# A change to a kernel

A Trainium2 kernel in raw Bass for eight cores. Each change is traced through the code before it is run; then its result is given, and at the end why.

## The inputs

From the reference program:

~~~python
D_MODEL = 1024
BATCH = 8
SEQ = 2048
DEPTH = 2
GRID_W = 64
CTX_LEN = 256
N_MIXERS = 2
EPS = 1e-6
CHUNK = 128
A_GROUPS = 8
A_WIDTH = 2 * D_MODEL
A_GW = A_WIDTH // A_GROUPS
HEAD_DIM = 64
B_Q_HEADS = D_MODEL // HEAD_DIM
B_KV_HEADS = 4
B_GROUP = B_Q_HEADS // B_KV_HEADS
Q_DIM = B_Q_HEADS * HEAD_DIM
KV_DIM = B_KV_HEADS * HEAD_DIM
WINDOW = 128
BLOCK = 128
ROPE_BASE = 10000.0
ROPE_PAIRS_AXIS = HEAD_DIM // 4
N_EXPERTS = 16
N_EXPERT_GROUPS = 4
EXPERTS_PER_GROUP = N_EXPERTS // N_EXPERT_GROUPS
TOP_K = 2
D_EXPERT = D_MODEL // 2
def setup_inputs(seed: int = 0) -> dict:
    key = jax.random.key(seed)
    ks = jax.random.split(key, 24)
    n_a = (DEPTH + N_MIXERS - 1) // N_MIXERS
    n_b = DEPTH // N_MIXERS
    nrm = jax.random.normal
    f32 = jnp.float32
    d = D_MODEL
    return {
        'x': nrm(ks[0], (BATCH, SEQ, d), f32),
        'c': nrm(ks[1], (BATCH, d), f32),
        'ctx': nrm(ks[2], (BATCH, CTX_LEN, d), f32),
        'c_ctx': nrm(ks[3], (d,), f32),
        'ada_w': nrm(ks[4], (DEPTH, d, 6 * d), f32) * (0.3 * d ** -0.5),
        'ada_b': nrm(ks[5], (DEPTH, 6 * d), f32) * 0.02,
        'norm1_g': 1.0 + 0.02 * nrm(ks[6], (DEPTH, d), f32),
        'norm2_g': 1.0 + 0.02 * nrm(ks[7], (DEPTH, d), f32),
        'a_w_in': nrm(ks[8], (n_a, d, 2 * A_WIDTH), f32) * d ** -0.5,
        'a_g_v': 1.0 + 0.02 * nrm(ks[9], (n_a, A_WIDTH), f32),
        'a_w_s': nrm(ks[10], (n_a, A_GROUPS, CHUNK, CHUNK), f32) * CHUNK ** -0.5,
        'a_b_s': nrm(ks[11], (n_a, A_GROUPS, CHUNK), f32) * 0.02,
        'a_w_out': nrm(ks[12], (n_a, A_WIDTH, d), f32) * A_WIDTH ** -0.5,
        'b_w_qkv': nrm(ks[13], (n_b, d, Q_DIM + 2 * KV_DIM), f32) * d ** -0.5,
        'b_sink': nrm(ks[14], (n_b, B_Q_HEADS), f32),
        'b_w_o': nrm(ks[15], (n_b, Q_DIM, d), f32) * Q_DIM ** -0.5,
        'router_w': nrm(ks[16], (d, N_EXPERTS), f32) * d ** -0.5,
        'router_b': nrm(ks[17], (N_EXPERTS,), f32) * 0.01,
        'moe_w_gate': nrm(ks[18], (DEPTH, N_EXPERTS, d, D_EXPERT), f32) * d ** -0.5,
        'moe_w_up': nrm(ks[19], (DEPTH, N_EXPERTS, d, D_EXPERT), f32) * d ** -0.5,
        'moe_w_down': nrm(ks[20], (DEPTH, N_EXPERTS, D_EXPERT, d), f32) * D_EXPERT ** -0.5,
        'final_g': 1.0 + 0.02 * nrm(ks[21], (d,), f32),
    }
~~~

## The kernel

This version passes the check below. Parts that the changes do not touch are left out, as marked.

~~~python
import numpy as np
import concourse.bass as bass
import concourse.mybir as mybir
from concourse.bass_utils import run_bass_kernel_spmd
F32 = mybir.dt.float32
BF16 = mybir.dt.bfloat16
AF = mybir.ActivationFunctionType
ALU = mybir.AluOpType
AX = mybir.AxisListType
D = 1024
NCTX = 256
NX = 2048
NT0 = 18
EPS = 1e-6
NE = 16
# ... lines 16 to 20 left out
GBC_OFF = 229376 - 12288
SM_OFF = GBC_OFF + 8192
SB_END = GBC_OFF
# ... lines 24 to 27 left out
class Ev:
    def __init__(self, nc, name, known):
        self.sem = nc.alloc_semaphore(name)
        self.known = known.setdefault(name, {})
        self.n = 0
    def up(self, inst, key):
        self.n += 1
        self.known[key] = self.n
        inst.then_inc(self.sem, 1)
    def landed(self, inst, key):
        self.n += 16
        self.known[key] = self.n
        inst.then_inc(self.sem, 16)
    def at(self, key):
        return self.known.get(key, 1)
class Region:
    def __init__(self, nc, lo, hi, tag):
        self.nc, self.lo, self.hi, self.cur, self.tag = nc, lo, hi, lo, tag
    def t(self, name, shape, dtype):
        nbytes = _DT_SIZE[dtype]
        for s in shape[1:]:
            nbytes *= s
        nbytes = (nbytes + 31) // 32 * 32
        assert self.cur + nbytes <= self.hi, (self.tag, name, self.cur + nbytes - self.hi)
        h = self.nc.alloc_sbuf_tensor_at("%s_%s" % (self.tag, name), list(shape), dtype, offset=self.cur)
        self.cur += nbytes
        return h
# ... lines 55 to 58 left out
def emit_program(known):
    nc = bass.Bass("TRN2", target_bir_lowering=False)
    C = Ctx()
    C.nc, C.known = nc, known
    def din(name, shape):
        return nc.dram_tensor(name, list(shape), F32, kind="ExternalInput").ap()
    I = Ctx()
# ... lines 66 to 82 left out
    I.wexp = [din("wexp%d" % l, [NE * 128, EW]) for l in range(2)]
    I.nrow = din("nrow", [2, D])
    I.ctab = din("ctab", [128, 400])
    I.cbf = din("cbf", [128, 384])
# ... lines 87 to 90 left out
    C.I = I
    C.out = nc.dram_tensor("out", [NX, D], F32, kind="ExternalOutput").ap()
    C.h2d = nc.dram_tensor("h2d", [NT0 * 128, D], BF16, kind="Internal").ap()
    C.xd = nc.dram_tensor("xd", [NT0 * 128, D], F32, kind="Internal").ap()
    C.yd = nc.dram_tensor("yd", [51 * 128, D], F32, kind="Internal").ap()
    C.msc = nc.dram_tensor("msc", [2, 2, 6 * D], F32, kind="Internal").ap()
    C.x_sb = nc.alloc_sbuf_tensor_at("x_sb", [128, NT0, D], F32, offset=X_OFF)
    C.hT = nc.alloc_sbuf_tensor_at("hT", [128, 8, 2304], BF16, offset=HT_OFF)
    C.gbc = nc.alloc_sbuf_tensor_at("gbc", [128, 2, D], F32, offset=GBC_OFF)
    sm = Region(nc, SM_OFF, 229376, "sm")
    C.cols = sm.t("cols", [128, 2, 4, 8, 2], F32)
    C.ident_f = sm.t("ident_f", [128, 128], F32)
    C.ident_b = sm.t("ident_b", [128, 128], BF16)
    C.rb = sm.t("rb", [128, NE], F32)
    C.ncol = sm.t("ncol", [128, 2, 2, 8], F32)
    C.ps = [nc.alloc_psum_tensor("ps%d" % i, [128, 512], F32) for i in range(8)]
    C.dve_step = Ev(nc, "dve_step", known)
    C.act_step = Ev(nc, "act_step", known)
    C.pool_step = Ev(nc, "pool_step", known)
    C.M = MoeEvents(nc, known)
# ... lines 111 to 122 left out
def load_gate_bc(C, e, ev, layer, gi, who, slot):
    vec = 2 if gi == 0 else 5
    src = C.msc[layer, who:who + 1, vec * 1024:(vec + 1) * 1024]
    ev.landed(e.dma_start(out=C.gbc[:, slot, :], in_=src.partition_broadcast(128)), (layer, gi, who))
def ps_bf16(C, b):
    return C.ps[b][:].bitcast(BF16)
def stage_adaln(C):
    nc, I, K = C.nc, C.I, C.known
    R = Region(nc, TMP_OFF, SB_END, "pa")
# ... lines 132 to 146 left out
    with nc.Block() as block:
        @block.sync
        def _(e):
# ... lines 150 to 153 left out
            for layer in range(2):
                e.wait_ge(m_done.sem, m_done.at((layer, 11)))
                msc_out.landed(e.dma_start(out=C.msc[layer], in_=m_sb[:]), layer)
# ... lines 157 to 159 left out
                for vi, vec in enumerate((0, 1, 3, 4)):
                    for who in range(2):
                        cols_in.landed(e.dma_start(
                            out=C.cols[:, layer, vi, :, who],
                            in_=C.msc[layer, who, vec * 1024:(vec + 1) * 1024].rearrange("(k p) -> p k", p=128),
                            allow_slow_non_contiguous=True), (layer, vi, who))
        @block.gpsimd
        def _(e):
            self_step(C.pool_step, e, e.memset(C.ident_f[:], 1.0), "ones")
            ident.up(e.affine_select(out=C.ident_f[:], in_=C.ident_f[:], pattern=[[-1, 128]],
                                     compare_op=ALU.is_equal, fill=0.0, base=0, channel_multiplier=1), 0)
# ... lines 171 to 191 left out
        def _(e):
# ... lines 193 to 205 left out
            for layer in range(2):
                for vi, wn in ((1, 0), (3, 1)):
                    for who in range(2):
                        e.scalar_tensor_tensor(
                            out=C.cols[:, layer, vi, :, who], in0=C.cols[:, layer, vi, :, who], scalar=1.0,
                            in1=C.ncol[:, layer, wn, :], op0=ALU.add, op1=ALU.mult)
def affine_evac(C, e, use_act, ev, key, dst, tok0, pt, layer, which, who):
    sh_v, gm_v = (0, 1) if which == 0 else (2, 3)
    for k in range(8):
        gm = C.cols[:, layer, gm_v, k, who:who + 1]
        sh = C.cols[:, layer, sh_v, k, who:who + 1]
        src = pt[:, k * 128:(k + 1) * 128]
        if use_act:
            i = e.activation(out=dst[:, k, tok0:tok0 + 128], in_=src, func=AF.Identity, scale=gm, bias=sh)
        else:
            i = e.tensor_scalar(out=dst[:, k, tok0:tok0 + 128], in0=src, scalar1=gm, scalar2=sh, op0=ALU.mult, op1=ALU.add)
    ev.up(i, key)
GROUPS = [[0, 1, 2, 3], [4, 5, 6, 7], [8, 9, 10, 11], [12, 13, 14, 15], [16, 17]]
def stage_gmlp(C):
    nc, I, K = C.nc, C.I, C.known
    R = Region(nc, TMP_OFF, SB_END, "pb")
# ... lines 227 to 232 left out
    junk = R.t("junk", [128, D], BF16)
# ... lines 234 to 244 left out
    gbc_in = Ev(nc, "b_gbc_in", K)
# ... lines 246 to 269 left out
    with nc.Block() as block:
        @block.sync
        def _(e):
            load_gate_bc(C, e, gbc_in, 0, 0, 0, 0)
            load_gate_bc(C, e, gbc_in, 0, 0, 1, 1)
            for t in tiles:
                src = I.ctx[t * 128:(t + 1) * 128, :] if t < 2 else I.x[(t - 2) * 128:(t - 1) * 128, :]
                if t >= 4:
                    e.wait_ge(xn_done.sem, xn_done.at(t - 4))
                x_in[t % 4].landed(e.dma_start(out=C.x_sb[:, t, :], in_=src), t)
# ... lines 280 to 355 left out
        def _(e):
            e.wait_ge(consts.sem, consts.at(0))
            for gi, g in enumerate(GROUPS):
                N = 128 * len(g)
                for ii, t in enumerate(g):
# ... lines 361 to 363 left out
                    self_step(C.act_step, e, e.activation(out=junk[:], in_=C.x_sb[:, t, :], func=AF.Square, accum_out=ssall[:, ii:ii + 1]), ("b", t))
# ... lines 365 to 385 left out
                for ii, t in enumerate(g):
                    for hf in range(2):
                        self_step(C.act_step, e, e.activation(out=junk[:], in_=vraw[:, ii, hf * 1024:(hf + 1) * 1024],
# ... lines 389 to 393 left out
        def _(e):
            e.memset(ones1[:], 1.0)
            self_step(C.dve_step, e, e.memset(eps[:], EPS), "b_eps")
            consts.up(e.drain(), 0)
            for gi, g in enumerate(GROUPS):
# ... lines 399 to 404 left out
                for ii, t in enumerate(g):
# ... lines 406 to 408 left out
                    xn_done.up(e.tensor_scalar(out=xn[t % 2][:], in0=C.x_sb[:, t, :], scalar1=rstd[:, ii:ii + 1], scalar2=None, op0=ALU.mult), t)
# ... lines 410 to 423 left out
                if gi == 0:
                    e.wait_ge(small_in.sem, small_in.at(2))
                    e.wait_ge(gbc_in.sem, gbc_in.at((0, 0, 1)))
                for ii, t in enumerate(g):
                    who = 1 if t < 2 else 0
                    vn_done.up(e.scalar_tensor_tensor(out=vraw[:, ii, :], in0=vraw[:, ii, :], scalar=rstdv[:, ii:ii + 1], in1=gv[:],
                                                      op0=ALU.mult, op1=ALU.mult), t)
                    if t >= 2:
                        e.wait_ge(out_mm.sem, out_mm.at((t - 2, 1)))
                    for b4 in range(4):
                        e.wait_ge(sp_mm.sem, sp_mm.at((t, b4)))
                        pm = 4 + (sp_mm.at((t, b4)) - 1) % 2
                        prod.up(e.tensor_tensor(
                            out=prodT[t % 2][:, 4 * b4:4 * b4 + 4, :], in0=C.ps[pm][:, :].rearrange("p (a n) -> p a n", a=4),
                            in1=uT[:, 4 * b4:4 * b4 + 4, ii * 128:(ii + 1) * 128], op=ALU.mult), (t, b4))
                    for half in range(2):
                        e.wait_ge(out_mm.sem, out_mm.at((t, half)))
                        if t >= 2:
                            e.wait_ge(x_done.sem, x_done.at(t - 2))
                        y_done.up(e.tensor_tensor(
                            out=tmpf[t % 2][:, half * 512:(half + 1) * 512], in0=C.ps[6 + half][:, :],
                            in1=C.gbc[:, who, half * 512:(half + 1) * 512], op=ALU.mult), (t, half))
                    e.wait_ge(y_done.sem, y_done.at((t, 1)))
                    x_done.up(e.tensor_tensor(out=C.x_sb[:, t, :], in0=C.x_sb[:, t, :], in1=tmpf[t % 2][:], op=ALU.add), t)
def norm_stats_act(C, e, tag, tiles, junk, ssall, rstd, eps, zeroed, ss_x):
    e.wait_ge(zeroed.sem, zeroed.at(0))
    for i, t in enumerate(tiles):
# ... lines 451 to 460 stand in the diff
def moe_consts():
    p = np.arange(128)
    tab = np.zeros((128, 400), np.float32)
    tab[:, 0:16] = 16 - np.arange(16)
    tab[:, 16:20] = 4 - np.arange(4)
    tab[:, 20:38] = np.concatenate([[-1], np.arange(1, 18) * 128])
    tab[:, 38:89] = np.arange(51)
    tab[:, 89:345] = (np.arange(16)[None, :] < np.arange(16)[:, None]).astype(np.float32).reshape(1, 256)
    tab[:, 345] = p
    tab[:, 346] = p + 1
    tab[:, 347:365] = np.arange(18)
    tab[:, 381:387] = RUN * np.arange(1, 7)
    tab[:, 387:397] = S * np.arange(1, 11)
    bft = np.zeros((128, 384), np.float32)
    bft[:, 0:128] = (p[:, None] < p[None, :])
    bft[:, 128:256] = p[None, :]
    bft[:, 256:384] = 1.0
    return tab, bft
def expert_rows(gate, up, down):
    g = gate.reshape(NE, 8, 128, DE).transpose(0, 2, 1, 3).reshape(NE * 128, 8 * DE)
# ... lines 481 to 487 stand in the diff
    def step(inst, key):
        C.dve_step.up(inst, (tag, key))
        e.wait_ge(C.dve_step.sem, C.dve_step.at((tag, key)))
    def wide(a, n=NE):
        return a.unsqueeze(2).to_broadcast([128, T, n])
    def over_t(a, n):
        return a.unsqueeze(1).to_broadcast([128, T, n])
    s_all, sb, q = Q.s_all[:, 0:T, :], Q.sb[:, 0:T, :], Q.q[:, 0:T, :]
    oh = [Q.oh1[:, 0:T, :], Q.oh2[:, 0:T, :]]
    m = Q.m[:, 0:T]
    sb4 = sb.rearrange("p t (g i) -> p (t g) i", i=4)
    gs, g1 = Q.gsc[:, 0:G4], Q.g1[:, 0:G4]
    gs3 = gs.rearrange("p (t g) -> p t g", g=4)
    g13 = g1.rearrange("p (t g) -> p t g", g=4)
    cexp, cgrp, thr, iv = C.ctab[:, 0:16], C.ctab[:, 16:20], C.ctab[:, 20:38], C.ctab[:, 38:38 + nv]
    tri = C.ctab[:, 89:345].rearrange("p (a b) -> p a b", a=16)
    step(e.tensor_tensor(out=sb, in0=s_all, in1=C.rb[:].unsqueeze(1).to_broadcast([128, T, NE]), op=ALU.add), 0)
# ... lines 505 to 507 left out
    step(e.drain(), 1)
    step(e.tensor_reduce(out=gs, in_=Q.t6[:, 0:G4, :], axis=AX.X, op=ALU.max), 2)
    step(e.tensor_reduce(out=m, in_=gs3, axis=AX.X, op=ALU.max), 3)
    step(e.tensor_tensor(out=g13, in0=gs3, in1=wide(m, 4), op=ALU.is_ge), 4)
    step(e.tensor_tensor(out=g13, in0=g13, in1=over_t(cgrp, 4), op=ALU.mult), 5)
    step(e.tensor_reduce(out=m, in_=g13, axis=AX.X, op=ALU.max), 6)
    step(e.tensor_tensor(out=g13, in0=g13, in1=wide(m, 4), op=ALU.is_equal), 7)
    step(e.tensor_scalar(out=g1, in0=g1, scalar1=1e30, scalar2=-1e30, op0=ALU.mult, op1=ALU.add), 8)
    step(e.tensor_tensor(out=sb4, in0=sb4, in1=g1.unsqueeze(2).to_broadcast([128, G4, 4]), op=ALU.add), 9)
    for n in range(2):
        step(e.tensor_reduce(out=m, in_=sb, axis=AX.X, op=ALU.max), (n, 0))
        step(e.tensor_tensor(out=q, in0=sb, in1=wide(m), op=ALU.is_ge), (n, 1))
        step(e.tensor_tensor(out=q, in0=q, in1=over_t(cexp, NE), op=ALU.mult), (n, 2))
        step(e.tensor_reduce(out=m, in_=q, axis=AX.X, op=ALU.max), (n, 3))
        step(e.tensor_tensor(out=oh[n], in0=q, in1=wide(m), op=ALU.is_equal), (n, 4))
        if n == 0:
            step(e.scalar_tensor_tensor(out=sb, in0=oh[0], scalar=-3e30, in1=sb, op0=ALU.mult, op1=ALU.add), (n, 5))
    gates_ready.up(e.tensor_tensor(out=Q.ohb[:, 0:T, :], in0=oh[0], in1=oh[1], op=ALU.add), (layer, "oh"))
    for n in range(2):
        step(e.tensor_tensor(out=q, in0=oh[n], in1=s_all, op=ALU.mult), ("w", n))
        step(e.tensor_reduce(out=Q.gate[:, n, 0:T], in_=q, axis=AX.X, op=ALU.add), ("ws", n))
    step(e.tensor_tensor(out=m, in0=Q.gate[:, 0, 0:T], in1=Q.gate[:, 1, 0:T], op=ALU.add), "den")
    step(e.reciprocal(out=m, in_=m), "rec")
    step(e.tensor_tensor(out=Q.gate[:, :, 0:T], in0=Q.gate[:, :, 0:T], in1=m.unsqueeze(1).to_broadcast([128, 2, T]), op=ALU.mult), "gate")
    e.wait_ge(rank_mm.sem, rank_mm.at(layer))
    tot = C.ps[4][:, T * NE:(T + 1) * NE]
    step(e.tensor_tensor(out=Q.cnt[:], in0=tot.unsqueeze(2).to_broadcast([128, NE, 18]),
                         in1=thr.unsqueeze(1).to_broadcast([128, NE, 18]), op=ALU.is_gt), "cnt")
    step(e.tensor_reduce(out=Q.vis[:], in_=Q.cnt[:], axis=AX.X, op=ALU.add), "vis")
    step(e.tensor_tensor(out=Q.cnt[:, :, 0:16], in0=tri, in1=Q.vis[:].unsqueeze(1).to_broadcast([128, NE, NE]), op=ALU.mult), "tri")
    step(e.tensor_reduce(out=Q.base[:], in_=Q.cnt[:, :, 0:16], axis=AX.X, op=ALU.add), "base")
# ... lines 539 to 563 stand in the diff
        return a.unsqueeze(1).to_broadcast([128, nv, n])
    def by_col(a, n=NE):
        return a.unsqueeze(2).to_broadcast([128, nv, n])
    step(e.tensor_tensor(out=ve, in0=by_visit(Q.vis[:]), in1=by_col(iv), op=ALU.is_le), "ve")
    step(e.tensor_reduce(out=w, in_=ve, axis=AX.X, op=ALU.add), "ev")
    step(e.tensor_tensor(out=ve, in0=by_visit(Q.base1[:]), in1=by_col(iv), op=ALU.is_le), "b0")
    step(e.tensor_tensor(out=ve, in0=ve, in1=by_visit(Q.base1[:]), op=ALU.mult), "b1")
    step(e.tensor_reduce(out=bst, in_=ve, axis=AX.X, op=ALU.max), "bst")
    step(e.tensor_tensor(out=q2, in0=iv, in1=bst, op=ALU.subtract), "qv")
    step(e.tensor_tensor(out=ve[:, :, 0:6], in0=by_col(q2, 6), in1=by_visit(C.ctab[:, 381:387], 6), op=ALU.is_ge), "r0")
    step(e.tensor_reduce(out=run, in_=ve[:, :, 0:6], axis=AX.X, op=ALU.add), "r1")
    step(e.scalar_tensor_tensor(out=q2, in0=run, scalar=-float(RUN), in1=q2, op0=ALU.mult, op1=ALU.add), "r2")
    step(e.tensor_tensor(out=run, in0=iv, in1=q2, op=ALU.subtract), "rs")
    step(e.tensor_scalar(out=q2, in0=q2, scalar1=0.5, scalar2=None, op0=ALU.is_lt), "start")
    step(e.tensor_tensor(out=ve[:, :, 0:10], in0=by_col(run, 10), in1=by_visit(C.ctab[:, 387:397], 10), op=ALU.is_ge), "s0")
    step(e.tensor_reduce(out=w2, in_=ve[:, :, 0:10], axis=AX.X, op=ALU.add), "s1")
    step(e.scalar_tensor_tensor(out=w2, in0=w2, scalar=-float(S), in1=run, op0=ALU.mult, op1=ALU.add), "s2")
    step(e.tensor_scalar(out=bst, in0=w, scalar1=float(KEPT) - 0.5, scalar2=None, op0=ALU.is_lt), "kept")
    step(e.scalar_tensor_tensor(out=run, in0=w, scalar=float(S), in1=w2, op0=ALU.add, op1=ALU.subtract), "k0")
    step(e.tensor_tensor(out=run, in0=run, in1=bst, op=ALU.mult), "k1")
    step(e.tensor_tensor(out=w2, in0=w2, in1=run, op=ALU.add), "slot")
    step(e.tensor_scalar(out=Q.slotoff[:, 0:nv], in0=Q.slot[0:1, 0:nv], scalar1=float(EW), scalar2=None, op0=ALU.mult), "slotoff")
    step(e.tensor_tensor(out=bst, in0=bst, in1=q2, op=ALU.mult), "l0")
# ... lines 587 to 593 stand in the diff
    step(e.tensor_scalar(out=Q.gid[:, 0:nv], in0=Q.tk[:, 0:nv], scalar1=-1.0, scalar2=0.0, op0=ALU.add, op1=ALU.max), "gid")
    tables.up(e.drain(), layer)
def number(e, name, cell, high):
    r = e.alloc_register(name)
    e.reg_load(r, cell)
    return r, e.snap(r, donate=True, min_val=0, max_val=high)
class MoeEvents:
    def __init__(self, nc, K):
        self.gbc_in = Ev(nc, "c_gbc_in", K)
        self.const_in = Ev(nc, "c_const_in", K)
        self.tab_in = Ev(nc, "c_tab_in", K)
        self.affine = Ev(nc, "c_affine", K)
        self.zeroed = Ev(nc, "c_zeroed", K)
        self.ss_x = Ev(nc, "c_ss_x", K)
        self.scaled = Ev(nc, "c_scaled", K)
        self.h_pool = Ev(nc, "c_h_pool", K)
        self.h_dve = Ev(nc, "c_h_dve", K)
        self.h_out = [Ev(nc, "c_h_out%d" % i, K) for i in range(3)]
        self.tr_mm = Ev(nc, "c_tr_mm", K)
        self.tr_act = Ev(nc, "c_tr_act", K)
        self.logits = Ev(nc, "c_logits", K)
        self.scores = Ev(nc, "c_scores", K)
# ... lines 616 to 621 stand in the diff
        self.x_out = Ev(nc, "c_x_out", K)
        self.x_in = [Ev(nc, "c_x_in%d" % i, K) for i in range(2)]
        self.rows_in = [Ev(nc, "c_rows_in%d" % i, K) for i in range(RING)]
        self.row_tr = Ev(nc, "c_row_tr", K)
        self.hT_done = Ev(nc, "c_hT_done", K)
        self.gate_mm = Ev(nc, "c_gate_mm", K)
        self.up_mm = Ev(nc, "c_up_mm", K)
        self.silu = Ev(nc, "c_silu", K)
        self.a_done = Ev(nc, "c_a_done", K)
        self.a_tr = Ev(nc, "c_a_tr", K)
        self.aT_done = Ev(nc, "c_aT_done", K)
        self.down_mm = Ev(nc, "c_down_mm", K)
        self.y_act = Ev(nc, "c_y_act", K)
        self.y_dve = Ev(nc, "c_y_dve", K)
        self.y_out = [Ev(nc, "c_y_out%d" % i, K) for i in range(2)]
        self.y_in = [Ev(nc, "c_y_in%d" % i, K) for i in range(2)]
        self.y_first = Ev(nc, "c_y_first", K)
        self.y_sum = Ev(nc, "c_y_sum", K)
        self.x_add = Ev(nc, "c_x_add", K)
def stage_moe(C, layer):
    nc, I, E = C.nc, C.I, C.M
    tiles = list(range(NT0)) if layer == 0 else list(range(2, NT0))
    T, t0 = len(tiles), tiles[0]
# ... lines 645 to 650 stand in the diff
    ring = R.t("ring", [128, RING, D], BF16)
    Q = Ctx()
    C.ctab = R.t("ctab", [128, 400], F32)
    C.cbf = R.t("cbf", [128, 384], BF16)
    wr = R.t("wr", [128, 8, NE], BF16)
    eps = R.t("eps", [128, 1], F32)
    ssall = R.t("ssall", [128, NT0], F32)
    rstd = R.t("rstd", [128, NT0], F32)
    Q.gid = R.t("gid", [128, 51], I32)
    Q.lidx = R.t("lidx", [128, 51], I32)
    Q.slotoff = R.t("slotoff", [1, 51], I32)
    Q.gate = R.t("gate", [128, 2, NT0], F32)
    Q.posi = R.t("posi", [128, 2, NT0], I32)
    V = Region(nc, R.cur, GBC_OFF, "pcv%d" % layer)
    hTv = [V.t("hTv%d" % i, [128, D], BF16) for i in range(2)]
# ... lines 666 to 673 stand in the diff
    Q.g1 = W.t("g1", [128, NT0 * 4], F32)
    Q.m = W.t("m", [128, NT0], F32)
    Q.ohb = W.t("ohb", [128, NT0, NE], BF16)
    Q.cnt = W.t("cnt", [128, NE, 18], F32)
    Q.vis, Q.base, Q.base1 = (W.t(name, [128, NE], F32) for name in ("vis", "base", "base1"))
    Q.pos = W.t("pos", [128, 2, NT0], F32)
    Q.ti = W.t("ti", [128, 2, NT0], I32)
    Q.vf = W.t("vf", [128, 2, NT0], F32)
    Q.rf = W.t("rf", [128, 2, NT0], F32)
# ... lines 683 to 691 stand in the diff
    tmpf = [P.t("tmpf%d" % i, [128, D], F32) for i in range(2)]
    P = slot_region(4, "pcm")
    Q.rr = [P.t("rr%d" % i, [128, NT0, 128], BF16) for i in range(2)]
# ... lines 695 to 700 stand in the diff
    def who(t):
        return 1 if t < 2 else 0
    with nc.Block() as block:
        @block.sync
        def _(e):
            for w in whos:
                E.const_in.landed(e.dma_start(out=bcs[w][:], in_=C.msc[layer, w:w + 1, 3 * D:4 * D].partition_broadcast(128)), (layer, "s", w))
# ... lines 708 to 716 stand in the diff
                e.wait_ge(h_ev[i].sem, h_ev[i].at((layer, t)))
                E.h_out[i % 3].landed(e.dma_start(out=C.h2d[t * 128:(t + 1) * 128, :], in_=hrow[i % 3][:]), (layer, t))
            for v in range(nv):
                e.wait_ge(E.y_act.sem, E.y_act.at((layer, v)))
# ... lines 721 to 726 stand in the diff
        @block.gpsimd
        def _(e):
            if layer == 0:
# ... lines 730 to 739 stand in the diff
                    continue
                e.wait_ge(E.scaled.sem, E.scaled.at((layer, t)))
                if i >= 3:
# ... lines 743 to 752 stand in the diff
                    e.wait_ge(E.down_mm.sem, E.down_mm.at((layer, v - S + RUN - 1, 1)))
                if v >= RING:
                    e.wait_ge(E.row_tr.sem, E.row_tr.at((layer, v - RING)))
# ... lines 756 to 765 stand in the diff
            for i in range(T + 1):
                if i < T:
                    if i >= 2:
                        e.wait_ge(E.x_add.sem, E.x_add.at((layer, tiles[i - 2])))
                    for n in range(2):
                        E.y_in[i % 2].landed(e.indirect_dma_start(
                            out=yb[i % 2][:, n, :], out_offset=None, in_=C.yd,
                            in_offset=bass.IndirectOffsetOnAxis(ap=Q.posi[:, n, i:i + 1], axis=0)), (layer, i, n))
                if i >= 1:
                    t = tiles[i - 1]
                    e.wait_ge(E.y_sum.sem, E.y_sum.at((layer, t)))
                    e.wait_ge(E.x_in[(i - 1) % 2].sem, E.x_in[(i - 1) % 2].at((layer, t)))
                    E.x_add.up(e.tensor_tensor(out=C.x_sb[:, t, :], in0=C.x_sb[:, t, :], in1=yb[(i - 1) % 2][:, 1, :], op=ALU.add), (layer, t))
        @block.tensor
        def _(e):
            e.wait_ge(E.tab_in.sem, E.tab_in.at((layer, 1)))
            def logits(i):
                e.wait_ge(E.tr_act.sem, E.tr_act.at((layer, tiles[i])))
                for k in range(8):
                    m = e.matmul(C.ps[5][:, i * NE:(i + 1) * NE], hTp[i % 2][:, k * 128:(k + 1) * 128], wr[:, k, :], start=(k == 0), stop=(k == 7))
                E.logits.up(m, (layer, tiles[i]))
            for i, t in enumerate(tiles):
# ... lines 788 to 791 left out
                for k in range(8):
                    m = e.transpose(out=pt[:, k * 128:(k + 1) * 128], in_=hrow[i % 3][:, k * 128:(k + 1) * 128], identity=C.ident_b[:])
# ... lines 794 to 797 left out
            e.wait_ge(E.chosen.sem, E.chosen.at((layer, "oh")))
            flat = Q.ohb[:].rearrange("p t x -> p (t x)")
            e.matmul(C.ps[4][:, 0:T * NE], C.cbf[:, 0:128], flat[:, 0:T * NE], start=True, stop=False)
            for n in range(T - 1):
                e.matmul(C.ps[4][:, (n + 1) * NE:T * NE].rearrange("p (t x) -> p t x", x=NE), C.cbf[:, 256:384],
                         Q.ohb[:, n:n + 1, :].to_broadcast([128, T - 1 - n, NE]), start=False, stop=(n == T - 2))
            for n in range(T):
                m = e.matmul(C.ps[4][:, T * NE:(T + 1) * NE], C.cbf[:, 256:384], Q.ohb[:, n, :], start=(n == 0), stop=(n == T - 1))
            E.rank_mm.up(m, layer)
            for k in range(2):
                e.wait_ge(E.chosen.sem, E.chosen.at((layer, "vv", k)))
                for n in range(T):
                    m = e.matmul(C.ps[5][:, 0:2 * nv], Q.rr[k][:, n, :], Q.vv[k][:, n, :, :].rearrange("p a v -> p (a v)"),
                                 start=(k == 0 and n == 0), stop=(k == 1 and n == T - 1))
            E.table_mm.up(m, layer)
            reg, off = {}, {}
            cache = e.get_value_cache()
            def weights_mm(out, lhsT, v, col, start, stop):
                at = off[v] + col
                m = e.matmul(out, lhsT, wall[:, bass.ds(at, 512)], start=start, stop=stop)
# ... lines 818 to 820 left out
            def row_transposes(v):
                e.wait_ge(E.rows_in[v % RING].sem, E.rows_in[v % RING].at((layer, v)))
                if v >= 1:
                    e.wait_ge(E.hT_done.sem, E.hT_done.at((layer, v - 1)))
                for k in range(8):
                    m = e.transpose(out=ps_bf16(C, 4)[:, k * 128:(k + 1) * 128], in_=ring[:, v % RING, k * 128:(k + 1) * 128], identity=C.ident_b[:])
                E.row_tr.up(m, (layer, v))
            def gate(v):
                reg[v], off[v] = number(e, "slot%d_%d" % (layer, v), Q.slotoff[0:1, v:v + 1], (S + KEPT - 1) * EW)
                if v == 0:
                    e.wait_ge(E.w_kept.sem, E.w_kept.at(layer))
                e.wait_ge(E.w_in[v % S].sem, E.w_in[v % S].at((layer, v)))
# ... lines 833 to 838 left out
            def up(v):
                if v >= 2:
                    e.wait_ge(E.a_done.sem, E.a_done.at((layer, v - 2)))
                for k in range(8):
                    m = weights_mm(C.ps[2 * (v % 2) + 1][:, :], hTv[v % 2][:, k * 128:(k + 1) * 128], v, (8 + k) * DE, k == 0, k == 7)
                E.up_mm.up(m, (layer, v))
# ... lines 845 to 861 left out
            e.wait_ge(E.tables.sem, E.tables.at(layer))
# ... lines 863 to 866 left out
            for v in range(nv):
                if v + 1 < nv:
                    gate(v + 1)
                a_transposes(v)
                if v + 1 < nv:
                    up(v + 1)
                if v + 2 < nv:
# ... lines 874 to 876 left out
        def _(e):
            e.wait_ge(E.zeroed.sem, E.zeroed.at(layer))
            for i, t in enumerate(tiles):
                self_step(C.act_step, e, e.activation(out=junk[:], in_=C.x_sb[:, t, :], func=AF.Square, accum_out=ssall[:, i:i + 1]), (tag, t))
            E.ss_x.up(e.activation(out=rstd[:, 0:T], in_=ssall[:, 0:T], func=AF.Sqrt, scale=1.0 / D, bias=eps[:, 0:1]), layer)
            for i, t in enumerate(tiles):
# ... lines 883 to 885 left out
                E.tr_act.up(e.activation(out=hTp[i % 2][:], in_=ps_bf16(C, 6 + i % 2)[:, :], func=AF.Copy), (layer, t))
            e.wait_ge(E.logits.sem, E.logits.at((layer, tiles[-1])))
            E.scores.up(e.activation(out=Q.s_all[:, 0:T, :], in_=C.ps[5][:, 0:T * NE].rearrange("p (t x) -> p t x", x=NE), func=AF.Sigmoid), layer)
            def rows(v):
                e.wait_ge(E.row_tr.sem, E.row_tr.at((layer, v)))
                if v == 0:
                    e.wait_ge(E.tables.sem, E.tables.at(layer))
# ... lines 893 to 903 left out
            for v in range(nv):
                if v + 1 < nv:
                    silu(v + 1)
                if v + 2 < nv:
# ... lines 908 to 911 left out
                E.y_act.up(e.activation(out=ysb[v % 2][:, 0:512], in_=C.ps[6][:, :], func=AF.Copy), (layer, v))
# ... lines 913 to 916 left out
        def _(e):
            e.memset(eps[:], EPS)
            e.memset(ssall[:], 0.0)
            E.zeroed.up(e.drain(), layer)
            e.wait_ge(E.const_in.sem, E.const_in.at((layer, "c")))
            for w in whos:
                self_step(C.dve_step, e, e.scalar_tensor_tensor(out=bcg[w][:], in0=bcg[w][:], scalar=1.0, in1=tmpf[0][:], op0=ALU.add, op1=ALU.mult), (tag, "bcg", w))
            E.affine.up(e.drain(), layer)
            e.wait_ge(E.ss_x.sem, E.ss_x.at(layer))
            self_step(C.dve_step, e, e.reciprocal(out=rstd[:, 0:T], in_=rstd[:, 0:T]), tag + "_rstd")
            for i, t in enumerate(tiles):
                if i >= 2:
                    e.wait_ge(h_ev[i - 2].sem, h_ev[i - 2].at((layer, tiles[i - 2])))
                E.scaled.up(e.scalar_tensor_tensor(out=tmpf[i % 2][:], in0=C.x_sb[:, t, :], scalar=rstd[:, i:i + 1], in1=bcg[who(t)][:],
                                                   op0=ALU.mult, op1=ALU.mult), (layer, t))
                if i % 2 == 1:
                    e.wait_ge(E.scaled.sem, E.scaled.at((layer, t)))
                    if i >= 3:
                        e.wait_ge(E.h_out[i % 3].sem, E.h_out[i % 3].at((layer, tiles[i - 3])))
# ... lines 936 to 942 stand in the diff
                if v >= 2:
                    e.wait_ge(E.a_tr.sem, E.a_tr.at((layer, v - 2)))
                E.a_done.up(e.tensor_tensor(out=A[v % 2][:], in0=C.ps[2 * (v % 2) + 1][:, :], in1=sg[v % 2][:], op=ALU.mult), (layer, v))
            gated(0)
            for v in range(nv):
                e.wait_ge(E.a_tr.sem, E.a_tr.at((layer, v)))
                if v >= 2:
                    e.wait_ge(E.down_mm.sem, E.down_mm.at((layer, v - 2, 1)))
                E.aT_done.up(e.tensor_copy(out=AT[v % 2][:], in_=ps_bf16(C, 5)[:, 0:DE]), (layer, v))
                if v + 1 < nv:
                    gated(v + 1)
                e.wait_ge(E.down_mm.sem, E.down_mm.at((layer, v, 1)))
                if v >= 2:
                    e.wait_ge(E.y_out[v % 2].sem, E.y_out[v % 2].at((layer, v - 2)))
                E.y_dve.up(e.tensor_copy(out=ysb[v % 2][:, 512:1024], in_=C.ps[7][:, :]), (layer, v))
            e.wait_ge(E.gbc_in.sem, E.gbc_in.at((layer, whos[-1])))
            for i, t in enumerate(tiles):
                y = yb[i % 2]
# ... lines 961 to 967 stand in the diff
    layer = 1
    R = Region(nc, QT_OFF, SB_END, "pd")
    C.qT = R.t("qT", [128, 8, NX], BF16)
    C.kT = R.t("kT", [128, 4, 2304], BF16)
    C.v_sb = R.t("v", [128, NT0, 4, 65], BF16)
    C.cos_off = R.cur
    C.cosT = R.t("cosT", [128, NX], F32)
    C.sinT = R.t("sinT", [128, NX], F32)
    C.sub_off = R.cur
    wv = R.t("wv", [128, 8, 256], BF16)
    xn = [R.t("xn%d" % i, [128, D], BF16) for i in range(2)]
    junk = R.t("junk", [128, D], BF16)
# ... lines 980 to 983 left out
    C.rope_in = Ev(nc, "d_rope_in", K)
    C.gbc1_in = Ev(nc, "d_gbc_in", K)
# ... lines 986 to 995 left out
    with nc.Block() as block:
# ... lines 997 to 1006 left out
        def _(e):
            norm_stats_act(C, e, "d", list(range(NT0)), junk, ssall, rstd, eps, zeroed, ss_x)
# ... lines 1009 to 1016 left out
        def _(e):
            e.memset(eps[:], EPS)
            e.memset(ssall[:], 0.0)
            zeroed.up(e.drain(), 0)
            e.wait_ge(ss_x.sem, ss_x.at(0))
            self_step(C.dve_step, e, e.reciprocal(out=rstd[:], in_=rstd[:]), "d_rstd")
            for t in range(NT0):
                if t >= 2:
                    e.wait_ge(tr_done.sem, tr_done.at(t - 2))
                xn_done.up(e.tensor_scalar(out=xn[t % 2][:], in0=C.x_sb[:, t, :], scalar1=rstd[:, t:t + 1], scalar2=None, op0=ALU.mult), t)
# ... lines 1027 to 1047 left out
def stage_qk(C):
    nc, I, K = C.nc, C.I, C.known
    R = Region(nc, C.sub_off, SB_END, "pd2")
# ... lines 1051 to 1071 left out
    with nc.Block() as block:
# ... lines 1073 to 1109 left out
        def _(e):
            e.wait_ge(C.rope_in.sem, C.rope_in.at(1))
            for u, (ch, tg) in enumerate(rots):
# ... lines 1113 to 1116 left out
                cos_done.up(e.tensor_tensor(out=t1[:], in0=C.ps[n % 3][:, :], in1=C.cosT[:, tg * 512:(tg + 1) * 512], op=ALU.mult), (ch, tg))
                e.wait_ge(perm_mm.sem, perm_mm.at((ch, tg)))
                sin_done.up(e.tensor_tensor(out=t2[:], in0=C.ps[3 + u % 2][:, :], in1=C.sinT[:, tg * 512:(tg + 1) * 512], op=ALU.mult), (ch, tg))
# ... lines 1120 to 1122 left out
def stage_attn(C):
    nc, I, K = C.nc, C.I, C.known
    R2 = Region(nc, HT_OFF, TMP_OFF, "pd3")
# ... lines 1126 to 1131 left out
    esink = R2.t("esink", [128, NE], F32)
    rsum = R2.t("rsum", [128, 4], F32)
    R3 = Region(nc, C.cos_off, C.cos_off + 16384, "pd3b")
# ... lines 1135 to 1163 left out
    with nc.Block() as block:
# ... lines 1165 to 1169 left out
        def _(e):
# ... lines 1171 to 1175 left out
            for g, (i, hk) in enumerate(heads):
# ... lines 1177 to 1180 left out
                self_step(C.pool_step, e, e.drain(), ("qzd", g))
# ... lines 1182 to 1249 left out
        def _(e):
# ... lines 1251 to 1254 left out
            def tail(i):
                for half in range(2):
# ... lines 1257 to 1259 left out
                    y_done.up(e.tensor_tensor(out=tmpf[:, half * 512:(half + 1) * 512], in0=C.ps[6 + half][:, :],
                                              in1=C.gbc[:, 0, half * 512:(half + 1) * 512], op=ALU.mult), (i, half))
            for g, (i, hk) in enumerate(heads):
# ... lines 1263 to 1272 left out
                o_done.up(e.tensor_tensor(
                    out=od, in0=O[:, :, :, 0:64], in1=rsum[:].rearrange("p (b c) -> p b c", b=2).unsqueeze(3).to_broadcast([128, 2, 2, 64]),
                    op=ALU.mult), (i, hk))
# ... lines 1276 to 1278 left out
def stage_final(C):
    nc, I, K = C.nc, C.I, C.known
    R = Region(nc, TMP_OFF, SB_END, "pf")
    fg = R.t("fg", [128, D], F32)
    junk = R.t("junk", [128, D], BF16)
# ... lines 1284 to 1291 left out
    with nc.Block() as block:
# ... lines 1293 to 1301 left out
        def _(e):
            for i in range(16):
                q = i % 2
                e.wait_ge(zeroed.sem, zeroed.at(i))
                self_step(C.act_step, e, e.activation(out=junk[:], in_=C.x_sb[:, 2 + i, :], func=AF.Square, accum_out=ss[q][:, 0:1]), ("g", i))
                root.up(e.activation(out=ss[q][:, 0:1], in_=ss[q][:, 0:1], func=AF.Sqrt, scale=1.0 / D, bias=eps[:, 0:1]), i)
        @block.vector
        def _(e):
            self_step(C.dve_step, e, e.memset(eps[:], EPS), "g_eps")
            e.wait_ge(fg_in.sem, fg_in.at(0))
            for i in range(17):
# ... lines 1313 to 1316 left out
                if i >= 1:
# ... lines 1318 to 1323 left out
                    ob_done.up(e.scalar_tensor_tensor(out=ob[q][:], in0=C.x_sb[:, 2 + j, :], scalar=ss[q][:, 0:1], in1=fg[:],
                                                      op0=ALU.mult, op1=ALU.mult), j)
def _const_tables():
# ... lines 1327 to 1333 left out
    for p in range(128):
        d = p % 64
        axis = d // 32
        half = (d % 32) // 16
        f = d % 16
        ang = (row if axis == 0 else col) * inv[f]
# ... lines 1340 to 1350 left out
def _wqk_layout(w):
    chunks = [w[:, c * 128:(c + 1) * 128] for c in range(8)]
    for hk in range(4):
        kh = w[:, 1024 + hk * 64:1024 + (hk + 1) * 64]
        chunks.append(np.concatenate([kh, kh], axis=1))
    return np.stack(chunks, axis=0)
def _prep(inputs):
# ... lines 1358 to 1360 left out
    ctab, cbf = moe_consts()
    ncol = np.stack([g["norm1_g"], g["norm2_g"]], axis=0)
    ncol = ncol.reshape(2, 2, 8, 128).transpose(3, 1, 0, 2)
    common = {
        "ada_w": f(g["ada_w"].reshape(2, D, 12, 512).transpose(0, 2, 1, 3)),
        "adab2": f(np.repeat(g["ada_b"][:, None, :], 2, axis=1)),
# ... lines 1367 to 1381 left out
        "ctab": f(ctab), "cbf": f(cbf),
# ... lines 1383 to 1386 left out
    for b in range(8):
        ccol = np.stack([g["c"][b].reshape(8, 128).T, g["c_ctx"].reshape(8, 128).T], axis=-1)
# ... lines 1389 to 1394 left out
def kernel(**inputs):
# ... lines 1396 to 1398 left out
    out = np.stack([np.asarray(r["out"]) for r in res.results], axis=0)
    return out.astype(np.float32)
~~~

## The check

Each version is built for the chip and then run in the instruction-level simulator with its race detector on. The run must end, and the outputs must be finite and agree with the reference within bounds. A version can fail by a data race, a semaphore race, a deadlock, NaN or inf, wrong values, a read of memory that it has not written, or a refusal by the build. The simulator fills memory that was never written with NaN and refuses most reads of bytes that still belong to an earlier tile.

## Change 1, to the kernel above

~~~diff
--- before.py
+++ after.py
@@ -451,10 +451,11 @@
         self_step(C.act_step, e, e.activation(out=junk[:], in_=C.x_sb[:, t, :], func=AF.Square, accum_out=ssall[:, i:i + 1]), (tag, t))
     ss_x.up(e.activation(out=rstd[:, 0:len(tiles)], in_=ssall[:, 0:len(tiles)], func=AF.Sqrt, scale=1.0 / D, bias=eps[:, 0:1]), 0)
 VIS = {0: 51, 1: 47}
-S = 5
+S = 6
 KEPT = 1
 RUN = 3
-RING = 6
+RING = 4
+EARLY = 4
 EW = 12288
 NO_ROW = 4096
 WALL_OFF = X_OFF
@@ -481,7 +482,7 @@
     u = up.reshape(NE, 8, 128, DE).transpose(0, 2, 1, 3).reshape(NE * 128, 8 * DE)
     d = down.reshape(NE, 4, 128, D).transpose(0, 2, 1, 3).reshape(NE * 128, 4 * D)
     return np.concatenate([g, u, d], axis=1)
-def route(C, e, Q, layer, T, t0, gates_ready, table_mm, rank_mm, tables):
+def route(C, e, Q, layer, T, t0, gates_ready, table_mm, rank_mm, loads, tables):
     nv = VIS[layer]
     tag = "c%d" % layer
     G4 = T * 4
@@ -539,25 +540,6 @@
     e.tensor_tensor(out=Q.vis[:], in0=Q.vis[:], in1=Q.base[:], op=ALU.add)
     step(e.drain(), "end")
     step(e.tensor_copy(out=Q.base1[:], in_=Q.base[:]), "base1")
-    step(e.tensor_scalar(out=Q.base[:], in0=Q.base[:], scalar1=128.0, scalar2=None, op0=ALU.mult), "base128")
-    step(e.tensor_tensor(out=sb, in0=C.ps[4][:, 0:T * NE].rearrange("p (t x) -> p t x", x=NE),
-                         in1=over_t(Q.base[:], NE), op=ALU.add), "off")
-    for n in range(2):
-        step(e.tensor_tensor(out=q, in0=oh[n], in1=sb, op=ALU.mult), ("p", n))
-        step(e.tensor_reduce(out=Q.pos[:, n, 0:T], in_=q, axis=AX.X, op=ALU.add), ("ps", n))
-    pos = Q.pos[:, :, 0:T]
-    step(e.tensor_copy(out=Q.posi[:, :, 0:T], in_=pos), "posi")
-    step(e.tensor_scalar(out=Q.ti[:, :, 0:T], in0=Q.posi[:, :, 0:T], scalar1=7, scalar2=None, op0=ALU.logical_shift_right), "shr")
-    step(e.tensor_copy(out=Q.vf[:, :, 0:T], in_=Q.ti[:, :, 0:T]), "vf")
-    step(e.scalar_tensor_tensor(out=Q.rf[:, :, 0:T], in0=Q.vf[:, :, 0:T], scalar=-128.0, in1=pos, op0=ALU.mult, op1=ALU.add), "rf")
-    for n in range(2):
-        vv = Q.vv[n]
-        step(e.tensor_tensor(out=Q.vm[:, 0:T, 0:nv], in0=over_t(iv, nv), in1=wide(Q.vf[:, n, 0:T], nv), op=ALU.is_equal), ("vm", n))
-        e.tensor_tensor(out=Q.rr[n][:, 0:T, :], in0=over_t(C.cbf[:, 128:256], 128), in1=wide(Q.rf[:, n, 0:T], 128), op=ALU.is_equal)
-        e.tensor_scalar(out=vv[:, 0:T, 0, :], in0=Q.vm[:, 0:T, 0:nv], scalar1=C.ctab[:, 346:347], scalar2=None, op0=ALU.mult)
-        e.tensor_tensor(out=vv[:, 0:T, 1, :], in0=Q.vm[:, 0:T, 0:nv], in1=wide(C.ctab[:, 347 + t0:347 + t0 + T], nv), op=ALU.mult)
-        gates_ready.up(e.drain(), (layer, "vv", n))
-    e.wait_ge(gates_ready.sem, gates_ready.at((layer, "vv", 1)))
     ve, w, w2 = Q.ve[:, 0:nv, :], Q.ev[:, 0:nv], Q.slot[:, 0:nv]
     bst, q2, run = Q.bst[:, 0:nv], Q.qv[:, 0:nv], Q.run[:, 0:nv]
     def by_visit(a, n=NE):
@@ -587,7 +569,26 @@
     step(e.tensor_tensor(out=q2, in0=q2, in1=bst, op=ALU.subtract), "l1")
     step(e.tensor_scalar(out=w, in0=w, scalar1=128.0, scalar2=C.ctab[:, 345:346], op0=ALU.mult, op1=ALU.add), "l2")
     step(e.scalar_tensor_tensor(out=w, in0=w, scalar=-float(NO_ROW), in1=q2, op0=ALU.add, op1=ALU.mult), "l3")
-    step(e.tensor_scalar(out=Q.lidx[:, 0:nv], in0=w, scalar1=float(NO_ROW), scalar2=None, op0=ALU.add), "lidx")
+    loads.up(e.tensor_scalar(out=Q.lidx[:, 0:nv], in0=w, scalar1=float(NO_ROW), scalar2=None, op0=ALU.add), layer)
+    step(e.tensor_scalar(out=Q.base[:], in0=Q.base[:], scalar1=128.0, scalar2=None, op0=ALU.mult), "base128")
+    step(e.tensor_tensor(out=sb, in0=C.ps[4][:, 0:T * NE].rearrange("p (t x) -> p t x", x=NE),
+                         in1=over_t(Q.base[:], NE), op=ALU.add), "off")
+    for n in range(2):
+        step(e.tensor_tensor(out=q, in0=oh[n], in1=sb, op=ALU.mult), ("p", n))
+        step(e.tensor_reduce(out=Q.pos[:, n, 0:T], in_=q, axis=AX.X, op=ALU.add), ("ps", n))
+    pos = Q.pos[:, :, 0:T]
+    step(e.tensor_copy(out=Q.posi[:, :, 0:T], in_=pos), "posi")
+    step(e.tensor_scalar(out=Q.ti[:, :, 0:T], in0=Q.posi[:, :, 0:T], scalar1=7, scalar2=None, op0=ALU.logical_shift_right), "shr")
+    step(e.tensor_copy(out=Q.vf[:, :, 0:T], in_=Q.ti[:, :, 0:T]), "vf")
+    step(e.scalar_tensor_tensor(out=Q.rf[:, :, 0:T], in0=Q.vf[:, :, 0:T], scalar=-128.0, in1=pos, op0=ALU.mult, op1=ALU.add), "rf")
+    for n in range(2):
+        vv = Q.vv[n]
+        step(e.tensor_tensor(out=Q.vm[:, 0:T, 0:nv], in0=over_t(iv, nv), in1=wide(Q.vf[:, n, 0:T], nv), op=ALU.is_equal), ("vm", n))
+        e.tensor_tensor(out=Q.rr[n][:, 0:T, :], in0=over_t(C.cbf[:, 128:256], 128), in1=wide(Q.rf[:, n, 0:T], 128), op=ALU.is_equal)
+        e.tensor_scalar(out=vv[:, 0:T, 0, :], in0=Q.vm[:, 0:T, 0:nv], scalar1=C.ctab[:, 346:347], scalar2=None, op0=ALU.mult)
+        e.tensor_tensor(out=vv[:, 0:T, 1, :], in0=Q.vm[:, 0:T, 0:nv], in1=wide(C.ctab[:, 347 + t0:347 + t0 + T], nv), op=ALU.mult)
+        gates_ready.up(e.drain(), (layer, "vv", n))
+    e.wait_ge(gates_ready.sem, gates_ready.at((layer, "vv", 1)))
     e.wait_ge(table_mm.sem, table_mm.at(layer))
     step(e.tensor_copy(out=Q.tk[:, 0:nv], in_=C.ps[5][:, 0:nv]), "tk0")
     step(e.scalar_tensor_tensor(out=Q.tk[:, 0:nv], in0=C.ps[5][:, nv:2 * nv], scalar=128.0, in1=Q.tk[:, 0:nv], op0=ALU.mult, op1=ALU.add), "tk")
@@ -616,6 +617,7 @@
         self.chosen = Ev(nc, "c_chosen", K)
         self.rank_mm = Ev(nc, "c_rank_mm", K)
         self.table_mm = Ev(nc, "c_table_mm", K)
+        self.loads = Ev(nc, "c_loads", K)
         self.tables = Ev(nc, "c_tables", K)
         self.w_kept = Ev(nc, "c_w_kept", K)
         self.w_in = [Ev(nc, "c_w_in%d" % i, K) for i in range(S)]
@@ -645,6 +647,8 @@
     nv = VIS[layer]
     tag = "c%d" % layer
     wall = nc.alloc_sbuf_tensor_at("pc%d_wall" % layer, [128, (S + KEPT) * EW], BF16, offset=WALL_OFF)
+    def slot_cols(s):
+        return wall[:, s * EW:(s + 1) * EW]
     def slot_region(s, name):
         return Region(nc, WALL_OFF + s * EW * 2, WALL_OFF + (s + 1) * EW * 2, name + str(layer))
     R = Region(nc, WALL_OFF + (S + KEPT) * EW * 2, GBC_OFF, "pc%d" % layer)
@@ -666,8 +670,9 @@
     A = [V.t("A%d" % i, [128, DE], BF16) for i in range(2)]
     AT = [V.t("AT%d" % i, [128, DE], BF16) for i in range(2)]
     sg = [V.t("sg%d" % i, [128, DE], BF16) for i in range(2)]
-    ysb = [V.t("ysb%d" % i, [128, D], F32) for i in range(2)]
-    W = Region(nc, R.cur, GBC_OFF, "pcr%d" % layer)
+    U = Region(nc, GBC_OFF, SM_OFF, "pcu%d" % layer)
+    ysb = [U.t("ysb%d" % i, [128, D], F32) for i in range(2)]
+    W = slot_region(5, "pcr")
     Q.s_all, Q.sb, Q.q, Q.oh1, Q.oh2 = (W.t(name, [128, NT0, NE], F32) for name in ("s_all", "sb", "q", "oh1", "oh2"))
     Q.t6 = W.t("t6", [128, NT0 * 4, 6], F32)
     Q.gsc = W.t("gsc", [128, NT0 * 4], F32)
@@ -683,9 +688,10 @@
     Q.vm = W.t("vm", [128, NT0, 51], BF16)
     Q.ve = W.t("ve", [128, 51, NE], F32)
     Q.ev, Q.bst, Q.qv, Q.run, Q.slot, Q.tk = (W.t(name, [128, 51], F32) for name in ("ev", "bst", "qv", "run", "slot", "tk"))
-    hrow = [W.t("hrow%d" % i, [128, D], BF16) for i in range(3)]
-    hTp = [W.t("hTp%d" % i, [128, D], BF16) for i in range(2)]
-    junk = W.t("junk", [128, D], BF16)
+    H = Region(nc, R.cur, GBC_OFF, "pch%d" % layer)
+    hrow = [H.t("hrow%d" % i, [128, D], BF16) for i in range(3)]
+    hTp = [H.t("hTp%d" % i, [128, D], BF16) for i in range(2)]
+    junk = H.t("junk", [128, D], BF16)
     P = slot_region(3, "pcp")
     bcg = [P.t("bcg%d" % i, [128, D], F32) for i in range(2)]
     bcs = [P.t("bcs%d" % i, [128, D], F32) for i in range(2)]
@@ -695,6 +701,7 @@
     Q.vv = [P.t("vv%d" % i, [128, T, 2, nv], BF16) for i in range(2)]
     P = slot_region(4, "pcy")
     yb = [P.t("yb%d" % i, [128, 2, D], F32) for i in range(2)]
+    gbc = slot_region(5, "pcg").t("gbc", [128, 2, D], F32)
     whos = (0, 1) if layer == 0 else (0,)
     h_ev = [E.h_pool if i % 2 == 0 else E.h_dve for i in range(T)]
     wexp = I.wexp[layer]
@@ -708,9 +715,6 @@
                 E.const_in.landed(e.dma_start(out=bcg[w][:], in_=C.msc[layer, w:w + 1, 4 * D:5 * D].partition_broadcast(128)), (layer, "g", w))
             E.const_in.landed(e.dma_start(out=tmpf[0][:], in_=I.nrow[layer:layer + 1, :].partition_broadcast(128)), (layer, "n"))
             E.const_in.landed(e.dma_start(out=C.ctab[:], in_=I.ctab), (layer, "c"))
-            for w in whos:
-                src = C.msc[layer, w:w + 1, 5 * D:6 * D]
-                E.gbc_in.landed(e.dma_start(out=C.gbc[:, w, :], in_=src.partition_broadcast(128)), (layer, w))
             for t in tiles:
                 E.x_out.landed(e.dma_start(out=C.xd[t * 128:(t + 1) * 128, :], in_=C.x_sb[:, t, :]), (layer, t))
             for i, t in enumerate(tiles):
@@ -721,6 +725,9 @@
                 e.wait_ge(E.y_dve.sem, E.y_dve.at((layer, v)))
                 E.y_out[v % 2].landed(e.dma_start(out=C.yd[v * 128:(v + 1) * 128, :], in_=ysb[v % 2][:]), (layer, v))
             e.wait_ge(E.down_mm.sem, E.down_mm.at((layer, nv - 1, 1)))
+            for w in whos:
+                src = C.msc[layer, w:w + 1, 5 * D:6 * D]
+                E.gbc_in.landed(e.dma_start(out=gbc[:, w, :], in_=src.partition_broadcast(128)), (layer, w))
             for i, t in enumerate(tiles):
                 E.x_in[i % 2].landed(e.dma_start(out=C.x_sb[:, t, :], in_=C.xd[t * 128:(t + 1) * 128, :]), (layer, t))
                 e.wait_ge(E.x_in[i % 2].sem, E.x_in[i % 2].at((layer, t)))
@@ -730,10 +737,8 @@
                 C.w_rows = e.to_reg(NE * 128 - 1)
             E.tab_in.landed(e.dma_start(out=wr[:], in_=I.wr), (layer, 0))
             E.tab_in.landed(e.dma_start(out=C.cbf[:], in_=I.cbf), (layer, 1))
-            if layer == 0:
-                C.w_rows = e.to_reg(NE * 128 - 1)
             for s in range(KEPT):
-                E.w_kept.landed(e.dma_start(out=wall[:, (S + s) * EW:(S + s + 1) * EW], in_=wexp[s * 128:(s + 1) * 128, :]), layer)
+                E.w_kept.landed(e.dma_start(out=slot_cols(S + s), in_=wexp[s * 128:(s + 1) * 128, :]), layer)
             e.wait_ge(E.affine.sem, E.affine.at(layer))
             for i, t in enumerate(tiles):
                 if i % 2 == 1:
@@ -743,10 +748,18 @@
                     e.wait_ge(E.h_out[i % 3].sem, E.h_out[i % 3].at((layer, tiles[i - 3])))
                     e.wait_ge(E.tr_mm.sem, E.tr_mm.at((layer, tiles[i - 3])))
                 E.h_pool.up(e.tensor_tensor(out=hrow[i % 3][:], in0=tmpf[i % 2][:], in1=bcs[who(t)][:], op=ALU.add), (layer, t))
+            def load(v):
+                E.w_in[v % S].landed(e.indirect_dma_start(
+                    out=slot_cols(v % S), out_offset=None, in_=wexp,
+                    in_offset=bass.IndirectOffsetOnAxis(ap=Q.lidx[:, v:v + 1], axis=0),
+                    bounds_check=C.w_rows, oob_is_err=False), (layer, v))
             e.wait_ge(E.x_out.sem, E.x_out.at((layer, tiles[-1])))
             e.wait_ge(E.scaled.sem, E.scaled.at((layer, tiles[-1])))
             for i in range(T - 3, T):
                 e.wait_ge(E.h_out[i % 3].sem, E.h_out[i % 3].at((layer, tiles[i])))
+            e.wait_ge(E.loads.sem, E.loads.at(layer))
+            for v in range(EARLY):
+                load(v)
             e.wait_ge(E.tables.sem, E.tables.at(layer))
             for v in range(nv):
                 if v >= S:
@@ -756,10 +769,8 @@
                 E.rows_in[v % RING].landed(e.indirect_dma_start(
                     out=ring[:, v % RING, :], out_offset=None, in_=C.h2d,
                     in_offset=bass.IndirectOffsetOnAxis(ap=Q.gid[:, v:v + 1], axis=0)), (layer, v))
-                E.w_in[v % S].landed(e.indirect_dma_start(
-                    out=wall[:, (v % S) * EW:(v % S + 1) * EW], out_offset=None, in_=wexp,
-                    in_offset=bass.IndirectOffsetOnAxis(ap=Q.lidx[:, v:v + 1], axis=0),
-                    bounds_check=C.w_rows, oob_is_err=False), (layer, v))
+                if v >= EARLY:
+                    load(v)
             e.wait_ge(E.down_mm.sem, E.down_mm.at((layer, nv - 1, 1)))
             for v in (nv - 2, nv - 1):
                 e.wait_ge(E.y_out[v % 2].sem, E.y_out[v % 2].at((layer, v)))
@@ -936,7 +947,7 @@
                         e.wait_ge(E.tr_mm.sem, E.tr_mm.at((layer, tiles[i - 3])))
                     E.h_dve.up(e.tensor_tensor(out=hrow[i % 3][:], in0=tmpf[i % 2][:], in1=bcs[who(t)][:], op=ALU.add), (layer, t))
             e.wait_ge(E.scores.sem, E.scores.at(layer))
-            route(C, e, Q, layer, T, t0, E.chosen, E.table_mm, E.rank_mm, E.tables)
+            route(C, e, Q, layer, T, t0, E.chosen, E.table_mm, E.rank_mm, E.loads, E.tables)
             def gated(v):
                 e.wait_ge(E.up_mm.sem, E.up_mm.at((layer, v)))
                 e.wait_ge(E.silu.sem, E.silu.at((layer, v)))
@@ -961,7 +972,7 @@
                 e.wait_ge(E.y_first.sem, E.y_first.at((layer, t)))
                 self_step(C.dve_step, e, e.scalar_tensor_tensor(out=y[:, 1, :], in0=y[:, 1, :], scalar=Q.gate[:, 1, i:i + 1], in1=y[:, 0, :],
                                                                 op0=ALU.mult, op1=ALU.add), (tag, "comb", t))
-                E.y_sum.up(e.tensor_tensor(out=y[:, 1, :], in0=y[:, 1, :], in1=C.gbc[:, who(t), :], op=ALU.mult), (layer, t))
+                E.y_sum.up(e.tensor_tensor(out=y[:, 1, :], in0=y[:, 1, :], in1=gbc[:, who(t), :], op=ALU.mult), (layer, t))
 QT_OFF = TMP_OFF
 def stage_qkv_norm(C):
     nc, I, K = C.nc, C.I, C.known
~~~

### Trace

1. Hunks in order.
- Constants: S 5→6, RING 6→4, new EARLY=4. They set the wall width, `w_in`, `rows_in`, and the ctab columns built from S.
- `route` gains `loads`; the position/`rr`/`vv` block moves below the `lidx` step, and `lidx` becomes `loads.up`.
- New event `loads`.
- New `slot_cols`.
- `ysb` moves to the bytes of `C.gbc`; W moves to slot 5; hrow/hTp/junk move to H at `R.cur`; a local `gbc` sits in slot 5.
- Sync: the gbc DMA moves after the last `down_mm`.
- Pool: a duplicate `C.w_rows` is removed; `w_kept` uses `slot_cols`; `load(v)` is added, with four loads before `tables`.
- DVE: new call argument; `y_sum` reads the local gbc.

2. Space. One slot is 12288*2 = 24576 bytes; seven make 172032.
- R: ring 8192, ctab 1600, cbf 768, wr 256, eps 32, ssall and rstd 192, three int tables 672, gate and posi 320. Sum 12032.
- V: hTv 4096, A 2048, AT 2048, sg 2048 = 10240. H: 6*2048 = 12288.
- The end is X_OFF+172032+12032+12288 = X_OFF+196352, against GBC_OFF 217088. X_OFF is left out; the fit needs X_OFF ≤ 20736. The old layout ended at X_OFF+193056 (R 16128, W 17184+12288), so growth is 3296 bytes. Even a 16384 base leaves 4352 bytes. No printed line shows an overflow.
- W in slot 5: five [18,16] F32 5760, t6 1728, gsc and g1 576, m 96, ohb 576, cnt 1152, vis group 192, pos/ti/vf/rf 640, vm 1856, ve 3264, six of 224 = 1344. Sum 17184 < 24576.
- U: 2*4096 = 8192, exactly SM_OFF−GBC_OFF. gbc 8192 fits slot 5.

3. Does the ctab still decode slots? `S * np.arange(1, 11)` gives 6..60; visits reach 50, floor 8, covered. RUN thresholds 3..18 cover an expert's at most 18 visits. A kept expert gets slot S+0 = 6, offset 73728, equal to the bound `(S + KEPT - 1) * EW`. Last column read: 73728+12288 = 86016, the wall width. `slot_cols(S + s)` writes that same slot 6.

4. Do the moved steps keep their operands? `base1` is copied from `Q.base` before the visit steps; these read `Q.vis` and `Q.base1` only. `base128` scales `Q.base` later, and only "off" reads the result. The moved block uses q, sb, pos, vf, rf, vm, rr, vv; the visit block uses ve, ev, slot, bst, qv, run. They are disjoint, so the swap changes no value.

5. `loads.up` drops a DVE self-wait. Does the next DVE instruction touch its bytes? `lidx` reads w (`Q.ev`) and writes `Q.lidx`; `base128` touches `Q.base`. Nothing later in `route` writes `Q.ev` or `Q.lidx`. Pool waits `E.loads.at(layer)` before reading `lidx`; the increment rides on the producing instruction. Ordered.

6. Early loads 0..3 write slots 0–3. x_sb is 18*4096 = 73728 bytes, exactly slots 0–2. Readers: Square on ACT (before `ss_x`, hence before `scaled`), the `scaled` ops, and the `x_out` DMAs. Pool waits the last `scaled` and the full `x_out` count; all increments are needed for that total.
Slot 3 holds bcg, bcs, tmpf. The last readers of bcs and tmpf are the h ops on Pool and DVE, of bcg the `scaled` ops, whose wait is named above. Pool waits `h_out` for i = T−3..T−1, covering all three semaphores; each DMA was issued after its `h_ev`. rr/vv (9216 plus at most 7344) are in slot 4 and W in slot 5, so DVE's ongoing work is untouched by the early loads.

7. Loads 4 and 5 come after `tables`. `tables.up(e.drain())` follows `table_mm`, so PE has read rr/vv and DVE has finished W. What is used later (gid, lidx, slotoff, gate, posi) is in R. PE's `ohb` reads precede `rank_mm`. Both slots are free.

8. Slot reuse: at v, `down_mm` of v−6+3−1 = v−4. The old run in slot v%6 starts at v−6 and lasts to v−4 at most. v=6 waits 2, v=50 waits 46. Ring: row_tr(v−4) guards index v%4. Is there a cycle? Pool at v has issued rows and loads through v−1. PE's down(v−4) seems to need rows about v−2 and gate(v−3); lines 874 to 876 are left out, but the old wait on down_mm(v−3) was tighter. row_tr(v−4) needs hT_done(v−5), an earlier visit. `loads` needs nothing from Pool's later queue. No cycle appears.

9. Could two loads share a semaphore in flight? `w_in[v % 6]` is reissued only after down_mm(v−4), and PE passed gate(v−6), waiting that load, before it. `rows_in[v % 4]` is guarded likewise by row_tr(v−4). No partial count can be met.

10. Tail visits beyond the real ones get row 4096 and no weights, so they may multiply stale slot bytes. With S=6 and RUN=3 some slots could be filled less often. Can that reach the output? Those visits write `yd` rows that no `posi` names, and each PSUM group restarts with `start`. The printed lines keep it from `out`; possible non-finite intermediates remain a small doubt.

11. V over H: hTv lies on hrow, A on hrow[2], AT and sg on hTp. `rows(0)` waits row_tr(0), which needs rows_in(0), issued after the `h_out` waits and `tables`. hTp was read by logits, before `scores` and so before `tables`. Later writers A, AT and sg sit downstream of hTv. Closed.

12. ysb on `C.gbc`. gmlp's readers and attention's `C.gbc[:, 0...]` reads are in other Blocks; the moe stage no longer reads it. After layer 0, `C.gbc1_in` belongs to the later stage; Pool waits `y_out` for nv−2 and nv−1, so no store still reads ysb. The final stage, as printed, reads fg.

13. Local gbc in slot 5. Sync waits down_mm(nv−1) first; every gate(v) has waited its `w_in`, the last slot-5 loads (v=47, or 41) included. DVE waits `gbc_in.at((layer, whos[-1]))`, all increments so far: 32, then 48. yb is in slot 4, x_sb in 0–2: no overlap with 5.

14. `C.w_rows`: the `if layer == 0:` context still assigns it before use. Semaphore total: +1 loads, +1 w_in, −2 rows_in, unchanged. Bank 4 is read by "off" before `vv`, `table_mm` and `tables`; the PE waits for `tables` after the bank-5 matmuls. No new bank overlap.

15. Weighing. The riskiest new access is the early load into slot 3 over bcs and tmpf, closed by the three `h_out` waits; next is weights over W in slot 5, closed by `tables`. Remaining doubts: unseen X_OFF and stale tail weights. The forecast is a pass.

Verdict before the run: it passes the check (chance of passing: 86 in 100).

### Result

The version produced NaN or inf.

~~~text
NonfiniteError: unnamed has 640 nonfinite elements, 0.9765625%
~~~

## Trying a fix

Step 10 names this fault as a doubt. The 640 nonfinite elements fit five columns of a [128, 512] result, 0.9765625% of it: likely a tail visit's matmul over unfilled slot bytes. There `w` is 16, past `C.w_rows`; counting ends over 15 experts gives every tail run real weights.

~~~diff
--- before.py
+++ after.py
@@ -548,5 +548,5 @@
         return a.unsqueeze(2).to_broadcast([128, nv, n])
     step(e.tensor_tensor(out=ve, in0=by_visit(Q.vis[:]), in1=by_col(iv), op=ALU.is_le), "ve")
-    step(e.tensor_reduce(out=w, in_=ve, axis=AX.X, op=ALU.add), "ev")
+    step(e.tensor_reduce(out=w, in_=ve[:, :, 0:NE - 1], axis=AX.X, op=ALU.add), "ev")
     step(e.tensor_tensor(out=ve, in0=by_visit(Q.base1[:]), in1=by_col(iv), op=ALU.is_le), "b0")
     step(e.tensor_tensor(out=ve, in0=ve, in1=by_visit(Q.base1[:]), op=ALU.mult), "b1")
~~~

Real visits keep their expert number, while tail visits now get 15, so row indices stay at most 2047 and each tail run start loads its slot. The existing `down_mm` wait guards those writes, and the late `gbc` store still follows every weight load. No count or space changes. The remaining risk is another nonfinite source, since the message does not name its tensor. Chance of passing: 85 in 100.

The patched version passed the check.

The run confirms that giving padding runs expert 15's weights removes the nonfinite values; it does not show which slot or visit held them, and the patched version was not run on a chip. The patch cures the fault and gives up the dropped padding loads. `slotoff` could instead point padding at filled slot 6. "row indices stay at most 2047" is false: visits that start no run keep `NO_ROW`, 4096.

## Why change 1 failed

A bounds-checked load that drops its rows leaves its slot as it was, so every slot that a visit reads must have been filled before. At a padding run start `lidx` was 2048+p against a bound of 2047. In the passing kernel `S = 5`, coprime to `RUN = 3`, likely spread the run starts over every slot, a protection that depends on the input.

On a chip. Only the checker objects to this; by the code and the pages no harm to the result on a chip follows (not run).

On a chip. Only the checker objects to this; by the code and the pages no harm to the result on a chip follows (not run).

The trace in hindsight. Step 10 held the cause and left it as a small doubt: it leaned on "The printed lines keep it from `out`". The check lists NaN or inf among its failures, and the message counts a tensor of 65536 elements, not the 2048*1024 of `out`, so keeping the values out of `out` does not meet the check.

Two sums were skipped. First, 2048+p against 2047: the "row 4096" of step 10 is false at a padding run start, where its "no weights" holds only because 2048+p also exceeds the bound. Second, run starts three apart fall on two residues modulo 6 but on all five modulo 5. Step 3 tested `S * np.arange(1, 11)` for range only, and step 7 called slots 4 and 5 "free", which covers readers, not contents. With `W = slot_region(5, "pcr")` putting float32 scratch where weights are read, the question was whether every slot a visit reads has been filled first. The patched version answers it by loading expert 15 at padding run starts.

The space totals in step 2 and the wait distances in step 8 recount correctly.

To carry over. When a change alters a slot count or moves scratch into weight slots, work out which slot each padding visit reads and whether a bounds-checked load that drops its rows ever filled it. Where the check covers intermediates, an unused result does not excuse stale operands that may hold NaN or inf.
